# A change to a kernel

A Trainium2 kernel in raw Bass. Each change is traced through the code before it is run; then its result is given, and at the end why.

## The inputs

From the reference program:

~~~python
D_MODEL = 1024
BATCH = 1
SEQ = 512
DEPTH = 1
POOL_WINDOWS = (2, 4, 8, 16)
POOL_GROUPS = len(POOL_WINDOWS)
POOL_GROUP_W = 128
POOL_W = POOL_GROUPS * POOL_GROUP_W
N_HEADS = 8
HEAD_DIM = 64
N_KV_GROUPS = 2
HEADS_PER_GROUP = N_HEADS // N_KV_GROUPS
ATTN_W = N_HEADS * HEAD_DIM
KV_W = N_KV_GROUPS * HEAD_DIM
N_KV_SLOTS = 6
N_NSA_BRANCHES = 3
CMP_BLOCK = 32
CMP_STRIDE = 16
CMP_HIDDEN = 128
SEL_BLOCK = 64
N_SELECT = 16
WINDOW = 512
QUERY_CHUNK = 16
ROPE_THETA = 500000.0
ROT_DIM = HEAD_DIM // 4
N_MERGE = 2
D_FF = 2816
CONV_WIDTH = 3
IN_W = POOL_W + ATTN_W + N_KV_SLOTS * KV_W + N_HEADS * N_NSA_BRANCHES + N_MERGE * D_MODEL
RMS_EPS = 1e-6
NEG_INF = -1e30
SEL_FORCE = 1e9
DEPTH_2 = 2
CHUNK = 64
Q_BLOCK = 128
EPS = 1e-6
GLA_HEADS = 4
GLA_DK = 64
GLA_DV = 128
GLA_RANK = 16
GLA_TAU = 16.0
DSA_HEADS = 4
DSA_HD = 128
IDX_HEADS = 8
IDX_HD = 64
TOPK_MAX = 256
DIFF_HEADS = 4
DIFF_HD = 64
BR_W = 512
N_BRANCH = 3
N_IN = int(sum(SIZES))
F32 = jnp.float32
def setup_inputs(seed=0):
    out = dict(first_inputs(seed))
    for name, value in second_inputs(seed + 1).items():
        if name != "x":
            out[name + "_2"] = value
    return out
def setup_inputs(seed=0):
    import zlib
    import numpy as np
    out = dict(_drawn_inputs(seed))
    spreads = {}
    factors = {'q_norm_g': 8.0,
     'k_norm_g': 8.0,
     'conv_b': 8.0,
     'norm_g_2': 2.858,
     'gla_ba_2': 2.958,
     'gla_norm_g_2': 7.579,
     'dsa_qn_g_2': 8.0,
     'dsa_kn_g_2': 8.0,
     'diff_qn_g_2': 8.0,
     'diff_kn_g_2': 8.0,
     'diff_lq1_2': 3.294,
     'diff_lk1_2': 8.0,
     'diff_lk2_2': 8.0}
    for name, (base, spread) in spreads.items():
        noise = np.random.default_rng([zlib.crc32(name.encode()), seed]).standard_normal(out[name].shape)
        drawn = base * np.exp(spread * noise) if base else spread * noise
        out[name] = jnp.asarray(drawn.astype(out[name].dtype))
    for name, factor in factors.items():
        out[name] = (out[name] * factor).astype(out[name].dtype)
    return out
~~~

## The kernel

This version passes the check below. Parts that the changes do not touch are left out, as marked.

~~~python
from contextlib import ExitStack
import numpy as np
import concourse.bass as bass
from concourse import mybir
F32 = mybir.dt.float32
F32R = mybir.dt.float32r
BF16 = mybir.dt.bfloat16
I32 = mybir.dt.int32
ALU = mybir.AluOpType
ACT = mybir.ActivationFunctionType
AX = mybir.AxisListType
P = 128
S = 512
D = 1024
KT = D // P
# ... lines 16 to 25 left out
ROUNDS = (8, 8, 6)
# ... lines 27 to 29 left out
CHUNK = 2048
OFF = (0, 128, 384, 768)
STEP = 384
# ... lines 33 to 35 left out
SC_AT = (0, 128, 0, 0)
# ... lines 37 to 67 left out
def positions(sections):
    at, c, t = {}, 0, 0
    for name, n, per in sections:
        at[name] = (c, n, t, per)
# ... lines 72 to 75 left out
FOUR_BANKS = ("q", "bq", "bk", "bv", "cz")
IN_FOUR = [(i, half) for half in range(2) for i in range(QT)]
IN_TWO = [(2 * pair + i, half) for pair in range(2) for half in range(2) for i in range(2)]
# ... lines 79 to 81 left out
assert CHUNKS % 2 == 0
def section(name, l=None):
    if l is None:
        return POS1[name]
    c, n, t, per = POS2[name]
    return CHUNKS1 + CHUNKS2 * l + c, n, TILES1 + TILES2 * l + t, per
def two_block_kernel(nc, x_in, pos_in, w_in, vec_in, cst_in, msk_in, cmpw_in, small_in, out):
    with ExitStack() as ctx:
        def sb(name, shape, dt):
            return ctx.enter_context(nc.sbuf_tensor(name, shape, dt))
        def sem(name):
            return ctx.enter_context(nc.semaphore(name))
# ... lines 94 to 102 stand in the diff
        alr_f = sb("alr_f", [P, S], F32)
        pp = [ctx.enter_context(nc.psum_tensor(f"pp{i}", [P, S], F32)) for i in range(2)]
        ps = [ctx.enter_context(nc.psum_tensor(f"ps{i}", [P, S], F32)) for i in range(2)]
        pt = [ctx.enter_context(nc.psum_tensor(f"pt{i}", [P, S], F32)) for i in range(2)]
        po = [ctx.enter_context(nc.psum_tensor(f"po{i}", [P, S], F32)) for i in range(2)]
        def wv(at, *dims):
            n = int(np.prod(dims))
            v = work[:, at:at + n]
            if len(dims) == 2:
                v = v.rearrange("p (a b) -> p a b", a=dims[0])
            elif len(dims) == 3:
                v = v.rearrange("p (a b c) -> p a b c", a=dims[0], b=dims[1])
            return v
# ... lines 116 to 129 left out
        raw_in = [sem(f"raw_in{i}") for i in range(2)]
        w_hi, w_lo = sem("w_hi"), sem("w_lo")
        mm_done, a_free = sem("mm_done"), sem("a_free")
        evac = sem("evac")
# ... lines 134 to 144 left out
        inv_ready, inv_spread, t_ready = sem("inv_ready"), sem("inv_spread"), sem("t_ready")
        h_free, nrm_hi, nrm_lo = sem("h_free"), sem("nrm_hi"), sem("nrm_lo")
# ... lines 147 to 157 left out
        yp_hi = sem("yp_hi")
        pool_in, pool_mm, poolw_in = sem("pool_in"), sem("pool_mm"), sem("poolw_in")
# ... lines 160 to 165 stand in the diff
        y_ready, y_lo, m_lo = sem("y_ready"), sem("y_lo"), sem("m_lo")
        lam_in, lam_sum, lam_exp = sem("lam_in"), sem("lam_sum"), sem("lam_exp")
# ... lines 168 to 171 left out
        suf_done, decayed, kdec_ready = sem("suf_done"), sem("decayed"), sem("kdec_ready")
        u_done, state_ready, gla_o = sem("u_done"), sem("state_ready"), sem("gla_o")
# ... lines 174 to 180 stand in the diff
        ix_acc, x_kept = sem("ix_acc"), sem("x_kept")
        o_turned, o_sq, o_sum, o_gated = sem("o_turned"), sem("o_sq"), sem("o_sum"), sem("o_gated")
# ... lines 183 to 192 left out
        def pairs(eng, n, body, peel=False, first=0):
# ... lines 194 to 201 left out
        def act_conv(act, c, slot):
            act.wait_ge(raw_in[slot], (c - slot) * 8 + 16)
            nc.scalar.activation(whi[:, slot, :], wraw[:, slot, :], ACT.Copy).then_inc(w_hi, 1)
        def dve_conv(dve, c, slot):
            dve.wait_ge(w_hi, c + 1)
            nc.vector.tensor_tensor(wlo[:, slot, :], wraw[:, slot, :], whi[:, slot, :].bitcast(F32),
                                    ALU.subtract).then_inc(w_lo, 1)
        def three(out_ap, a, b, start, stop):
            (ah, al), (bh, bl) = a, b
            nc.tensor.matmul(out_ap, ah, bh, start=start, stop=False)
            nc.tensor.matmul(out_ap, ah, bl, start=False, stop=False)
            return nc.tensor.matmul(out_ap, al, bh, start=False, stop=stop)
        def high_first(pe, c, out_ap, steps, moving, start, stop):
            for n, (w, act_, ready) in enumerate(steps):
                ready()
# ... lines 217 to 219 left out
            pe.wait_ge(w_lo, c + 1)
            for n, (w, act_, _) in enumerate(steps):
# ... lines 222 to 224 left out
        def weights(slot, kt, cols):
            return [w[:, slot, 0:kt * cols].rearrange("p (k n) -> p k n", k=kt) for w in (whi, wlo)]
        def pe_tile(pe, t, par, product):
# ... lines 228 to 238 stand in the diff
                    wh, wl = weights(slot, kt, cols)
                    if late is not None and isinstance(j, int) and 2 * j + k == 0:
                        t = t0
                        for part in late:
                            for m in range(per):
                                if part is late[0]:
                                    pe.wait_ge(evac, t + m - 1)
                                if part is late[0] and m == 0 and name == "wout2":
                                    pe.wait_ge(w_lo, c + 1)
                                elif part is late[0] and m == 0:
                                    high_first(pe, c, pp[(par0 + k * per) % 2][:, :], [
                                        ((wh[:, x, 0:P], wl[:, x, 0:P]), (h[0][:, x, :], h[1][:, x, :]),
                                         lambda x=x: ready(x)) for x in part], False, True, False)
# ... lines 252 to 258 left out
                                if part is late[1]:
                                    last.then_inc(mm_done, 1)
                        continue
                    for m in range(per):
                        t = t0 + (2 * j + k) * per + m
                        def product(bank):
                            if m == 0:
                                return high_first(pe, c, bank[:, :], [
                                    ((wh[:, x, 0:P], wl[:, x, 0:P]), (h[0][:, x, :], h[1][:, x, :]),
                                     lambda x=x: ready(x) if ready is not None and late is None and k == 0 else None)
                                    for x in range(kt)], False, True, True)
                            for x in range(kt):
                                cc = slice(m * P, m * P + P)
                                last = three(bank[:, :], (wh[:, x, cc], wl[:, x, cc]),
                                             (h[0][:, x, :], h[1][:, x, :]), x == 0, x == kt - 1)
                            return last
# ... lines 275 to 279 left out
        def pe_tm(pe, name, l, cols):
            c0, n, t0, per = section(name, l)
            par0, slot0 = par_of(name, l)
            for k in range(n):
# ... lines 284 to 286 left out
                for i in range(QT):
                    def product(bank):
                        for x in range(KT):
                            tt = slice(i * P, i * P + P)
                            last = three(bank[:, 0:cols], (hhi[:, x, tt], hlo[:, x, tt]),
                                         (wh[:, x, 0:cols], wl[:, x, 0:cols]), x == 0, x == KT - 1)
                        return last
                    pe_tile(pe, t0 + k * per + i, (par0 + k * per + i) % 2, product)
        def pe_tile_part(pe, name, l, n, part, parts):
            c0, _, t0, per = section(name, l)
# ... lines 297 to 309 left out
        def par_of(name, l):
            c, _, t, _ = section(name, l)
            return t % 2, c % 2
        def act_tiles(act, name, l, evacuate, only=None):
            c0, n, t0, per = section(name, l)
            par0, slot0 = par_of(name, l)
            def body(j):
                for k in range(min(2, n)):
                    for m in range(per):
                        t = t0 + (2 * j + k) * per + m
                        act.wait_ge(mm_done, t + 1)
                        evacuate(pp[(par0 + k * per + m) % 2], (2 * j + k) * per + m, m).then_inc(evac, 1)
                    act_next(act, name, l, c0 + 2 * j + k, (slot0 + k) % 2)
            if only is not None:
                body(only)
            else:
                pairs(act, max(1, n // 2), body, peel=is_last(name, l))
# ... lines 327 to 331 left out
        def dve_next(dve, name, l, after=None):
            c0, n, t0, per = section(name, l)
            _, slot0 = par_of(name, l)
            def body(j):
                for k in range(min(2, n)):
                    if not is_last(name, l) or c0 + 2 * j + k + 2 < CHUNKS:
                        dve_conv(dve, c0 + 2 * j + k + 2, (slot0 + k) % 2)
                    if after is not None:
                        for m in range(per):
                            after((2 * j + k) * per + m, t0 + (2 * j + k) * per + m)
            pairs(dve, max(1, n // 2), body, peel=is_last(name, l))
# ... lines 343 to 352 left out
        def swap_tile(n):
            name, l, at = (("cmp", None, 1), ("up0", None, 3), ("iq", 0, 3), ("iq", 1, 3))[n]
            return section(name, l)[2] + at
        HALVES = slice(0, 256), slice(256, 512)
# ... lines 357 to 402 left out
        def pe_raw(pe, n, name, l, j, step, width=P):
            c0, _, t0, per = section(name, l)
# ... lines 405 to 472 left out
        def dve_normed(dve, n):
            if n >= 2:
                dve.wait_ge(inv_spread, n - 1)
            for k in range(KT):
                nc.vector.scalar_tensor_tensor(out=normed(n, k), in0=xT[:, k, :], scalar=gain(n, k), in1=ps[1][:, :],
                                               op0=ALU.mult, op1=ALU.mult).then_inc(t_ready, 1)
        def dve_swap(dve, n):
            for k in range(KT):
                dve.wait_ge(nrm_hi, KT * n + k + 1)
                nc.vector.tensor_tensor(hlo[:, k, :], normed(n, k), hhi[:, k, :].bitcast(F32),
                                        ALU.subtract).then_inc(nrm_lo, 1)
        def h_ready(pe, n):
            return lambda x: pe.wait_ge(nrm_lo, KT * n + x + 1)
# ... lines 486 to 499 left out
        ang, kk, both, pos_f = wv(6144, 40), wv(6208, 40), wv(6272, 80), wv(6400, QT + 1)
# ... lines 501 to 511 left out
        hidr = work[:, T + 6464:T + 6720].rearrange("p (g t n) -> p g t n", g=2, t=4)
        cp_f = work[:, T:T + 1024].rearrange("p (i g m) -> p i g m", i=4, g=2)
# ... lines 514 to 516 left out
        mg_f += [xT[:, j, :] for j in range(6)] + [alr_f[:, :], wv(11264, S)]
        v32 = xT[:, 6:8, :].rearrange("p a b -> p (a b)").rearrange("p (i n) -> p i n", i=QT)
        br_f = wv(10240, 2, S)
# ... lines 520 to 525 stand in the diff
        vr = [[rv(9216 + 1024 * b + 512 * y, 4, P) for y in range(2)] for b in range(2)]
        yr = [rv(0, 4, S), rv(2048, 4, S)]
        yp = [rv(5120, 4, S), rv(7168, 4, S)]
# ... lines 529 to 531 left out
        MW_X = (4, 5, 6, 7, 0, 1, 2, 3)
# ... lines 533 to 626 left out
        def pe_score_pair(pe, s, i):
            t, b, w, n, at = s // 2, s % 2, P * (i + 1), 8 * s + 2 * i, SC_AT[i]
# ... lines 629 to 640 left out
        def pe_mask_pair(bank, s, rows, at_mask):
            for g in range(2):
                for i in rows:
                    at = SC_AT[i] + i * P
# ... lines 645 to 678 left out
        def dve_scale_pair(dve, s, i0, i1):
            t, b = s // 2, s % 2
            dve.wait_ge(ex_done, 8 * s + 2 * i1)
            cols = slice(2 * i0, 2 * i1)
# ... lines 683 to 695 left out
        def pe_turn_pair(pe, s, kbs):
# ... lines 697 to 701 left out
            for g in range(2):
                if n >= 2:
                    pe.wait_ge((pt_hi, pt_lo)[g], n)
                for kb in kbs:
                    for i in range(kb, QT):
                        at = (i - kb) * P + (turn_at(kb) if len(kbs) > 1 else 0)
# ... lines 708 to 770 left out
        def copy_to(dst, func=ACT.Copy, **kw):
            return lambda bank, n, m: nc.scalar.activation(tile(dst, n), bank[:, :], func, **kw)
# ... lines 773 to 795 left out
        def pe_branch(pe, name, l, operand, ready, chunks=None, tiles=range(4)):
# ... lines 797 to 803 left out
                    def product(bank):
                        if m == 0:
                            return high_first(pe, c0 + k, bank[:, :], [
                                ((wh[:, x, 0:P], wl[:, x, 0:P]), (y[0][:, x, :], y[1][:, x, :]), lambda x=x: ready(k, x))
                                for x in range(4)], False, True, True)
                        for x in range(4):
                            cc = slice(m * P, m * P + P)
                            last = three(bank[:, :], (wh[:, x, cc], wl[:, x, cc]), (y[0][:, x, :], y[1][:, x, :]),
                                         x == 0, x == 3)
                        return last
# ... lines 814 to 845 left out
        def dve_add_x(dve, src, n, t):
            dve.wait_ge(evac, t + 1)
            nc.vector.tensor_tensor(tile(xT, n), tile(xT, n), tile(src, n), ALU.add).then_inc(x_ready, 1)
# ... lines 849 to 853 left out
        FF_ORDER = [([], []), ([], []), ([0], []), ([1], []), ([2], [3]), ([4], [5]), ([6], []), ([7], [])]
        def pe_tm_tile(pe, name, l, n, first=0, end=KT, ready=None):
# ... lines 856 to 870 left out
        def act_tm_tile(act, name, l, n, dst, func=ACT.Copy, convert=True):
# ... lines 872 to 883 left out
        def pe_wide(pe, name, l, p, first=0, end=4, ready=None):
# ... lines 885 to 903 left out
        def act_wide(act, name, l, i, dst, func=ACT.Copy):
# ... lines 905 to 1085 left out
        T_LAYER = 24
# ... lines 1087 to 1495 left out
        def dve_layer(dve, l):
# ... lines 1497 to 1695 left out
            else:
                c0, _, t0, _ = section("wout2", l)
# ... lines 1698 to 1724 left out
        def pool_layer(pool, l):
            p0 = PART1 + PART_LAYER * l
            v0 = U1 + 8 * l
# ... lines 1728 to 1732 left out
            def low_part(c):
                pool.wait_ge(w_hi, c + 1)
                nc.gpsimd.tensor_tensor(wlo[:, c % 2, :], wraw[:, c % 2, :], whi[:, c % 2, :].bitcast(F32),
                                        ALU.subtract).then_inc(w_lo, 1)
            c0 = section("bq", l)[0]
            pool.wait_ge(w_lo, c0 + 1)
            for k in range(-1, 12):
                low_part(c0 + k + 2)
                if k == 6:
                    pool.wait_ge(evac, section("bgate", l)[2])
# ... lines 1743 to 1747 left out
            pool.wait_ge(pv_done, v0 + 4)
# ... lines 1749 to 1767 left out
            pool.wait_ge(evac, section("agate", l)[2])
            for i in range(QT):
                nc.gpsimd.tensor_tensor(a_f[:, i, :], a_f[:, i, :], z_a[:, i, :], ALU.mult).then_inc(o_gated, 1)
            for x in range(KT):
                pool.wait_ge(part_hi, p0 + 9 + x + 1)
                nc.gpsimd.tensor_tensor(mr[1][:, x, :], merged[:, x, :], mr[0][:, x, :].bitcast(F32),
# ... lines 1774 to 1779 stand in the diff
        def act_ff(act, r, k):
# ... lines 1781 to 1786 stand in the diff
        def _(pe):
            pe.wait_ge(zeros_in, 1)
            zeros = hidr.rearrange("p g t n -> p (g t n)")
            for _ in range(6):
                nc.tensor.matmul(pt[0][:, 0:256], zeros[:, 0:P], zeros, start=True, stop=True)
            def front(n, x):
                wh, wl = weights(n // 2, KT, 256)
                cc = slice(n % 2 * P, n % 2 * P + P)
                bank = (po[0], po[1], pp[0], pp[1])[n]
                return three(bank[:, :], (wh[:, x, cc], wl[:, x, cc]), (hhi[:, x, :], hlo[:, x, :]), x == 0, x == KT - 1)
            banks = (po[0], po[1], pp[0], pp[1])
            first = [[(w[:, 0, n % 2 * P:n % 2 * P + P]) for w in weights(n // 2, KT, 256)] for n in range(4)]
# ... lines 1799 to 1819 left out
            for n in range(4):
                for x in range(4, KT):
# ... lines 1822 to 1825 left out
                    if n % 2 == 0 and x == 6:
                        pe.wait_ge(w_lo, 1 + n // 2)
                    last = front(n, x)
                last.then_inc(mm_done, 1)
# ... lines 1830 to 1881 left out
            c0, n, t0, per = section("nsag")
# ... lines 1883 to 1904 left out
            pe.wait_ge(evac, t0 + 1)
# ... lines 1906 to 1908 left out
            last.then_inc(small_done, 1)
            for s in range(PAIRS + 1):
                if s < PAIRS and s % 2 == 0:
                    pe.wait_ge(ring_in, s // 2 + 1)
                for i in range(QT):
# ... lines 1914 to 1929 left out
                    if s in (PAIRS - 3, PAIRS - 2) and i == 3:
# ... lines 1931 to 1933 left out
                        for b in range(2):
                            g = 2 * (s - PAIRS + 3) + b
                            nc.tensor.matmul(ps[b][:, :], poolw[:, g, :], u_f[:, g, :], start=True,
# ... lines 1937 to 1945 left out
                      lambda k, x: pe.wait_ge(yp_lo if k < 2 else y_lo, x + 1), range(1, 4))
            pe_fm(pe, "wout", None, mw, KT, 256, lambda x: pe.wait_ge(m_lo, x - 3) if x >= 4 else pe.wait_ge(m_lo2, x + 1),
                  late=(MW_X[0:4], MW_X[4:8]))
# ... lines 1949 to 1955 stand in the diff
                pe_layer(pe, l)
        @block.scalar
        def _(act):
# ... lines 1959 to 1961 left out
            def first_high(c, p):
                act.wait_ge(w_begun[c][p] if p < 3 else raw_in[c], 16)
                cols = slice(512 * p, 512 * p + 512)
                nc.scalar.activation(whi[:, c, cols], wraw[:, c, cols], ACT.Copy).then_inc(w_first, 1)
                if p == 3:
                    act.drain().then_inc(w_hi, 1)
            def first_x(k):
# ... lines 1969 to 1971 left out
                nc.scalar.activation(hhi[:, k, :], xT[:, k, :], ACT.Copy, scale=gain(0, k)).then_inc(xg_hi, 1)
# ... lines 1973 to 1980 left out
            c0, _, t0, _ = section("u")
            par0, slot0 = par_of("u", None)
            for n in range(4):
                act.wait_ge(mm_done, t0 + n + 1)
                nc.scalar.activation(u_f[:, n, :], (po[0], po[1], pp[0], pp[1])[n][:, :], ACT.Copy).then_inc(evac, 1)
# ... lines 1986 to 1993 left out
            c0, _, t0, _ = section("cmp")
            par0, slot0 = par_of("cmp", None)
            for n in range(2):
# ... lines 1997 to 1999 left out
                act.wait_ge(mm_done, t0 + n + 1)
# ... lines 2001 to 2045 left out
            c0, _, t0, _ = section("vsw")
# ... lines 2047 to 2071 left out
            c0, n, t0, per = section("mg")
# ... lines 2073 to 2122 left out
            c0, n, t0, per = section("merge1")
# ... lines 2124 to 2127 left out
            for k in range(1, n):
                for m in range(4):
                    tt = 4 * k + m
                    if tt in (4, 6):
                        at = 6144 if tt == 4 else 7424
# ... lines 2133 to 2147 left out
            act.dma_start(xT[:, :, :], x_in).then_inc(x_back, 16)
            act_out(act, "wout", None, prod_f, 1)
            for r in range(3):
# ... lines 2151 to 2156 stand in the diff
                        act_root(act, 1)
# ... lines 2158 to 2164 stand in the diff
                    nc.scalar.activation(vl_f[:, k, :], pp[1 - par0][:, :], ACT.Copy).then_inc(evac, 1)
                    if k == ROUNDS[r] - 1:
                        act_ff(act, r, k)
                    act_conv(act, c0 + k + 2, (c0 + k) % 2)
                    for j in first if k < ROUNDS[r] - 1 else []:
                        act_ff(act, r, j)
# ... lines 2171 to 2178 stand in the diff
                act_layer(act, l)
        def dve_cmp_factors(dve, cp):
            dve.wait_ge(cs_exp, 2)
            dve.wait_ge(kcd_ready, 2)
            nc.vector.tensor_reduce(csum, cp, AX.X, ALU.add)
# ... lines 2184 to 2186 left out
            gate = bass.AP(g_f.tensor, g_f.offset, [g_f.ap[0], [24, 4], [12, 2], [3, 4]])
# ... lines 2188 to 2190 left out
            first = csum[:, 0:8]
# ... lines 2192 to 2229 left out
        def dve_window(dve, g, w, span=1, end=None):
            src, bufs = u_f[:, g, :], [xT[:, 4, :], xT[:, 5, :]]
            cur = {1: src, 2: bufs[0], 4: bufs[1], 16: bufs[1]}[span]
            while span < (w if end is None else end):
                dst = bufs[0] if cur is not bufs[0] else bufs[1]
# ... lines 2235 to 2247 left out
        def _(dve):
# ... lines 2249 to 2255 left out
            for what, a, b in FRONT:
                if what == "w":
# ... lines 2258 to 2260 left out
                    cols = slice(512 * b, 512 * b + 512)
# ... lines 2262 to 2323 left out
            for x in range(4):
                lo_g, hi_g = col(V_ROPE + ROT * x, 8), col(V_ROPE + ROT * x + 8, 8)
                for y, (table, gain) in enumerate(((cos_t, lo_g), (sin_t, hi_g), (cos_t, hi_g), (sin_t, lo_g))):
                    if x == 0 or x >= 2:
                        dst = rope_t[(0, 3, 1, 2)[x]][y]
                    else:
                        dst = rope_t[3][y]
# ... lines 2331 to 2395 left out
            c0, n, t0, per = section("mg")
            _, slot0 = par_of("mg", None)
            for s in range(PAIRS + 1):
# ... lines 2399 to 2441 left out
                if s == PAIRS - 1:
                    for x in range(2, 4):
                        dve.wait_ge(yp_hi, x - 1)
                        nc.vector.tensor_tensor(yp[1][:, x, :], u_f[:, x, :], yp[0][:, x, :].bitcast(F32),
                                                ALU.subtract).then_inc(yp_lo, 1)
            dve_conv(dve, c0 + 9, (slot0 + 9) % 2)
            c0, n, t0, per = section("merge1")
            def merged_low(x):
                dve.wait_ge(part_hi, 8 + x + 1)
                nc.vector.tensor_tensor(mw[1][:, x, :], mg_f[x], mw[0][:, x, :].bitcast(F32), ALU.subtract).then_inc(m_lo2, 1)
# ... lines 2452 to 2464 left out
            for r in range(3):
                c0, n, t0, per = section(f"up{r}")
                if r == 0:
                    dve_conv(dve, c0 + 2, c0 % 2)
                    dve_normed(dve, 1)
                    dve_swap(dve, 1)
                    dve_conv(dve, c0 + 3, (c0 + 1) % 2)
                for k in range(ROUNDS[r]):
                    if r == 0 and k < 2:
                        dve.wait_ge(evac, t0 + 2 * k + 2)
                        for raw in (gp_f, vl_f):
                            nc.vector.tensor_tensor(raw[:, k, :], raw[:, k, :], ps[1][:, :], ALU.mult)
# ... lines 2477 to 2482 stand in the diff
                    nc.vector.scalar_tensor_tensor(out=y[:, 1:S], in0=gp[:, 0:S - 1], scalar=col(V_CONVW + FF_TILES + ft),
                                                   in1=y[:, 1:S], op0=ALU.mult, op1=ALU.add)
                    dve.drain()
                    nc.vector.scalar_tensor_tensor(out=y[:, 2:S], in0=gp[:, 0:S - 2], scalar=col(V_CONVW + ft),
# ... lines 2487 to 2503 stand in the diff
                dve_layer(dve, l)
        @block.gpsimd
        def _(pool):
            pool.dma_start(vec[:, 0:V_FFN], vec_in[:, 0:V_FFN]).then_inc(gain_in, 16)
            nc.gpsimd.memset(stat[:, 60:61], 1.0).then_inc(warm, 1)
            for k in range(1, 4):
                pool.wait_ge(sq_ready, 2 * k + 1)
                pool.drain()
                last = nc.gpsimd.tensor_tensor(squares(0, 0), squares(0, 0), squares(0, k), ALU.add)
# ... lines 2513 to 2523 left out
            pool.wait_ge(evac, section("vsw")[2] + 4)
# ... lines 2525 to 2539 left out
            for x in range(4):
                pool.wait_ge(part_hi, x + 1)
                nc.gpsimd.tensor_tensor(yn[1][:, x, :], q_f[:, x, :], yn[0][:, x, :].bitcast(F32),
                                        ALU.subtract).then_inc(y_lo, 1)
            for j, x in enumerate(MW_X[0:4]):
                pool.wait_ge(part_hi, 4 + j + 1)
                nc.gpsimd.tensor_tensor(mw[1][:, x, :], mg_f[x], mw[0][:, x, :].bitcast(F32),
# ... lines 2547 to 2555 stand in the diff
            for l in range(LAYERS):
                pool_layer(pool, l)
        assert len(set(stage_no.values())) == 1, stage_no
        @block.sync
        def _(sp):
            for what, a, b in FRONT[0:1] + FRONT[2:]:
                if what == "w":
                    sp.dma_start(wraw[:, a, 512 * b:512 * b + 512], w_in[a][:, 512 * b:512 * b + 512]
                                 ).then_inc(w_begun[a][b] if b < 3 else raw_in[a], 16)
# ... lines 2565 to 2570 left out
            with sp.Fori(1, CHUNKS // 2) as j:
                for k in range(2):
                    sp.wait_ge(w_lo, 2 * j + k - 1)
                    sp.dma_start(wraw[:, k, :], w_in[bass.ds(2 * j + k, 1)].rearrange("a p n -> p (a n)")
                                 ).then_inc(raw_in[k], 16)
            for k in range(3):
                sp.wait_ge(x_ready, 5 * KT + 2 * k + 2)
                sp.dma_start(out[:, 2 * k:2 * k + 2, :], xT[:, 2 * k:2 * k + 2, :]).then_inc(out_done, 16)
            sp.wait_ge(x_ready, 5 * KT + 7)
            sp.dma_start(out[:, 6, :], xT[:, 6, :]).then_inc(out_done, 16)
            sp.wait_ge(x_half, 4)
            sp.dma_start(out[:, 7, HALVES[0]], xT[:, 7, HALVES[0]]).then_inc(out_done, 16)
            sp.wait_ge(x_ready, 6 * KT)
            sp.dma_start(out[:, 7, HALVES[1]], xT[:, 7, HALVES[1]]).then_inc(out_done, 16)
# ... lines 2585 to 2588 left out
def _stream(a):
    chunks = []
# ... lines 2591 to 2612 left out
    for m, half in ((a["w_pool_out"][0], 0), (a["w_pool_out"][0], 1), (nsa_out, 1), (nsa_out, 0)):
        put(m[:, 512 * half:512 * half + 512])
    columns(a["w_out"][0])
    up, down = a["w_up"][0], a["w_down"][0]
    first = 0
# ... lines 2618 to 2649 left out
def _vectors(a):
    v = np.zeros((P, NVEC), np.float32)
    def cols(at, x):
# ... lines 2653 to 2712 left out
    for at in (0, 32, 64):
# ... lines 2714 to 2735 left out
~~~

## The check

Each version is built for the chip and then run in the instruction-level simulator with its race detector on. The run must end, and the outputs must be finite and agree with the reference within bounds. A version can fail by a data race, a semaphore race, a deadlock, NaN or inf, wrong values, a read of memory that it has not written, or a refusal by the build. The simulator fills memory that was never written with NaN and refuses most reads of bytes that still belong to an earlier tile. The race detector takes semaphore waits and drains, with what follows from them, as order. Queue order serves between TensorE's matmuls and transposes, except in the row-tile case below; on another engine it does not order a compute instruction's write after an earlier compute instruction's read, whatever the distance. It also counts as data races, when nothing orders them, two engines on one PSUM bank and 32-partition quadrant, reads included; two matmuls from different row tiles of one tiling mode into one bank and quadrant; and two Pool instructions in which different Q7 cores both read or both write the same 16 partitions, the cores being counted from each operand's start partition. A wait on an engine's compute instruction covers its earlier compute instructions. Most reads of SBUF or PSUM bytes last written under another tensor's name are refused, padding included.

## Change 1, to the kernel above

~~~diff
--- before.py
+++ after.py
@@ -94,9 +94,17 @@
         xT = sb("xT", [P, KT, S], F32)
         hhi, hlo = sb("hhi", [P, KT, S], F32R), sb("hlo", [P, KT, S], F32R)
         wraw = sb("wraw", [P, 2, CHUNK], F32)
-        whi, wlo = sb("whi", [P, 2, CHUNK], F32R), sb("wlo", [P, 2, CHUNK], F32R)
+        whi = sb("whi", [P, 2, CHUNK], F32R)
+        wlo_at = nc.sbuf_base
+        wlo = sb("wlo", [P, 2, CHUNK], F32R)
+        split_at = nc.sbuf_base
         split = sb("split", [P, 11328], F32R)
+        work_at = nc.sbuf_base
         work = sb("work", [P, 15360], F32)
+        assert nc.sbuf_base - work_at == 4 * 15360 and work_at - split_at == 4 * 11328 and split_at - wlo_at == 8 * CHUNK
+        wlo_f = nc.alloc_sbuf_tensor_at("wlo_f", [P, 2, CHUNK], F32, offset=wlo_at)
+        split_f = nc.alloc_sbuf_tensor_at("split_f", [P, 11328], F32, offset=split_at)
+        work_r = nc.alloc_sbuf_tensor_at("work_r", [P, 15360], F32R, offset=work_at)
         vec, cst, msk = sb("vec", [P, NVEC], F32), sb("cst", [P, NCST], F32), sb("msk", [P, NMSK], BF16)
         stat = sb("stat", [P, 64], F32)
         nst = sb("nst", [P, 240], F32)
@@ -160,6 +168,8 @@
         part_hi = sem("part_hi")
         ff_conv, ff_sig, ff_prod, ff_hi = sem("ff_conv"), sem("ff_sig"), sem("ff_prod"), sem("ff_hi")
         ff_lo = sem("ff_lo")
+        sum_made, sum_high, sum_low, a_split = sem("sum_made"), sem("sum_high"), sem("sum_low"), sem("a_split")
+        seven_done, seven_kept, seven_read = sem("seven_done"), sem("seven_kept"), sem("seven_read")
         iw_turned, iw_kept = sem("iw_turned"), sem("iw_kept")
         ix_parts, ix_done, ix_relu = sem("ix_parts"), sem("ix_done"), sem("ix_relu")
         x_ready = sem("x_ready")
@@ -174,7 +184,7 @@
         out_done = sem("out_done")
         tm_squared, tm_summed, tm_root, tm_fin = sem("tm_squared"), sem("tm_summed"), sem("tm_root"), sem("tm_fin")
         tq_done, tk_done, tk_hi, q_out = sem("tq_done"), sem("tk_done"), sem("tk_hi"), sem("q_out")
-        small_done, g_tm_out = sem("small_done"), sem("g_tm_out")
+        small_done = sem("small_done")
         kr_ready, kc_out, vz_in = sem("kr_ready"), sem("kc_out"), sem("vz_in")
         t_done, t_hi, t_lo = sem("t_done"), sem("t_hi"), sem("t_lo")
         ln_sq, ln_sum, ln_rt, ln_fin = sem("ln_sq"), sem("ln_sum"), sem("ln_rt"), sem("ln_fin")
@@ -228,11 +238,11 @@
             if not (isinstance(t, int) and t < 2):
                 pe.wait_ge(evac, t - 1)
             product(pp[par]).then_inc(mm_done, 1)
-        def pe_fm(pe, name, l, h, kt, cols, ready=None, late=None, only=None, first=0):
+        def pe_fm(pe, name, l, h, kt, cols, ready=None, late=None, only=None, first=0, chunks=2):
             c0, n, t0, per = section(name, l)
             par0, slot0 = par_of(name, l)
             def body(j):
-                for k in range(min(2, n)):
+                for k in range(min(chunks, n)):
                     slot = (slot0 + k) % 2
                     c = c0 + 2 * j + k
                     pe.wait_ge(w_hi, c + 1)
@@ -520,6 +530,21 @@
         prod_f = wv(8192, KT, S)
         gp_f, vl_f, dn_f = wv(0, KT, S), wv(4096, KT, S), wv(8192, KT, S)
         cv_f, sg_f = wv(12288, 2, S), wv(13312, 2, S)
+        def four(buffer, at, n):
+            return buffer[:, at:at + 4 * n].rearrange("p (a b) -> p a b", a=4)
+        t_at = [(split_f, split, 8192 + 1024 * i) for i in range(3)] + [(work, work_r, 14336)]
+        t_f, t_lo_r = [four(f, at, 256) for f, _, at in t_at], [four(r, at, 256) for _, r, at in t_at]
+        t_hi_r = [four(work_r, 8192 + 1024 * i, 256) for i in range(4)]
+        raw_q, hi_q, lo_q, low_f = [[[w[:, 1, :].rearrange("p (k n) -> p k n", k=KT)[:, 4 * x:4 * x + 4, P * m:P * m + P]
+                                      for x in range(2)] for m in range(2)] for w in (wraw, whi, wlo, wlo_f)]
+        s_f = [low_f[1][0]] + [four(work, 4096 + 512 * (2 * i + 1), P) for i in range(1, 4)]
+        s_lo_r = [lo_q[1][0]] + [four(work_r, 4096 + 512 * (2 * i + 1), P) for i in range(1, 4)]
+        s_hi_r = [hi_q[1][0]] + [four(work_r, 4096 + 512 * 2 * i, P) for i in range(1, 4)]
+        S_ORDER = (1, 0, 3, 2)
+        bank_1, bank_2, bank_3, bank_4, bank_5, bank_6 = (b[:, 0:256] for b in (pt[0], pt[1], ps[0], ps[1], po[1], po[0]))
+        bank_7 = bank_1
+        def seven_no(r, k):
+            return (0, 0, ROUNDS[1] // 2)[r] + k // 2
         pt_r = [[rv(2560 * b + TRI * y, TRI) for y in range(2)] for b in range(2)]
         qr = [[rv(5120 + 1024 * b + 512 * y, 512) for y in range(2)] for b in range(2)]
         kr = [[rv(7168 + 1024 * b + 512 * y, 512) for y in range(2)] for b in range(2)]
@@ -1774,6 +1799,100 @@
                                         ALU.subtract).then_inc(m_lo, 1)
             if l == LAYERS - 1:
                 stage_end(pool, "pool")
+        def pe_seven(pe, r, k):
+            name = f"up{r}"
+            c, n = section(name)[0] + k, seven_no(r, k)
+            pe.wait_ge(w_hi, c + 1)
+            pe.wait_ge(a_split, n + 1)
+            if n == 0:
+                pe.wait_ge(sum_low, 4)
+            else:
+                pe.wait_ge(seven_read, n)
+            first, second = slice(0, 256), slice(256, 512)
+            def quarter(m, x):
+                return hi_q[m][x], lo_q[m][x]
+            def tokens(x, half):
+                return hhi[:, 4 * x:4 * x + 4, half], hlo[:, 4 * x:4 * x + 4, half]
+            def product(bank, w, h):
+                for x in range(4):
+                    last = three(bank, (w[0][:, x, :], w[1][:, x, :]), (h[0][:, x, :], h[1][:, x, :]), x == 0, x == 3)
+                return last
+            product(bank_1, quarter(0, 0), tokens(0, first)).then_inc(seven_done, 1)
+            product(bank_2, quarter(0, 1), tokens(1, first)).then_inc(seven_done, 1)
+            pe.wait_ge(sum_low, 3 * n + 4 + 1)
+            product(bank_6, (s_hi_r[1], s_lo_r[1]), (t_hi_r[1], t_lo_r[1])).then_inc(seven_done, 1)
+            pe.wait_ge(sum_low, 3 * n + 4 + 2)
+            product(bank_5, (s_hi_r[0], s_lo_r[0]), (t_hi_r[0], t_lo_r[0])).then_inc(seven_done, 1)
+            pe.wait_ge(sum_low, 3 * n + 4 + 3)
+            product(bank_3, (s_hi_r[3], s_lo_r[3]), tokens(1, second)).then_inc(seven_done, 1)
+            pe.wait_ge(w_lo, c + 1)
+            pe.wait_ge(seven_kept, n + 1)
+            product(bank_7, (s_hi_r[2], s_lo_r[2]), (t_hi_r[2], t_lo_r[2])).then_inc(seven_done, 1)
+            product(bank_4, quarter(1, 1), (t_hi_r[3], t_lo_r[3])).then_inc(mm_done, 2)
+        def act_keep(act, r, k):
+            act.wait_ge(seven_done, 6 * seven_no(r, k) + 1)
+            nc.scalar.activation(gp_f[:, k, HALVES[1]], bank_1, ACT.Copy).then_inc(seven_kept, 1)
+        def act_quarters(act, c):
+            act.wait_ge(raw_in[1], (c - 1) * 8 + 16)
+            both = [w[:, 1, :].rearrange("p (k n) -> p k n", k=KT)[:, :, 0:P] for w in (whi, wraw)]
+            nc.scalar.activation(*both, ACT.Copy)
+            nc.scalar.activation(hi_q[1][1], raw_q[1][1], ACT.Copy).then_inc(w_hi, 1)
+        def act_sum_parts(act, r, k):
+            for j, i in enumerate(S_ORDER):
+                act.wait_ge(sum_made, 4 * seven_no(r, k) + 4 + 4)
+                nc.scalar.activation(s_hi_r[i], s_f[i], ACT.Copy).then_inc(sum_high, 1)
+        def act_down(act, r):
+            c0, n, t0, per = section(f"down{r}")
+            par0, slot0 = par_of(f"down{r}", None)
+            for k in range(n):
+                for m in range(per):
+                    t = t0 + per * k + m
+                    act.wait_ge(mm_done, t + 1)
+                    nc.scalar.activation(gp_f[:, per * k + m, :], pp[(par0 + m) % 2][:, :], ACT.Copy).then_inc(evac, 1)
+                if k < n - 1:
+                    act_conv(act, c0 + k + 2, (slot0 + k) % 2)
+                else:
+                    act_quarters(act, c0 + k + 2)
+        def dve_down(dve, r):
+            c0, n, t0, per = section(f"down{r}")
+            slot0 = par_of(f"down{r}", None)[1]
+            for k in range(n):
+                if k < n - 1:
+                    dve_conv(dve, c0 + k + 2, (slot0 + k) % 2)
+                for m in range(per):
+                    dve_add_x(dve, gp_f, per * k + m, t0 + per * k + m)
+        def dve_quarters(dve, c):
+            dve.wait_ge(w_hi, c + 1)
+            both = [w[:, 1, :].rearrange("p (k n) -> p k n", k=KT)[:, :, 0:P] for w in (wlo, wraw, whi)]
+            nc.vector.tensor_tensor(both[0], both[1], both[2].bitcast(F32), ALU.subtract)
+            nc.vector.tensor_tensor(lo_q[1][1], raw_q[1][1], hi_q[1][1].bitcast(F32), ALU.subtract).then_inc(a_split, 1)
+        def dve_sum_parts(dve, r, k):
+            for j, i in enumerate(S_ORDER):
+                dve.wait_ge(sum_high, 4 * seven_no(r, k) + 4 + j + 1)
+                nc.vector.tensor_tensor(s_lo_r[i], s_f[i], s_hi_r[i].bitcast(F32), ALU.subtract
+                                        ).then_inc(sum_low if j < 3 else w_lo, 1)
+        def pool_weight_sums(pool, r, k):
+            name = f"up{r}"
+            c0, _, t0, _ = section(name)
+            pool.wait_ge(raw_in[1], (c0 + k - 1) * 8 + 16)
+            pool.wait_ge(mm_done, t0 + 2 * (k - 1))
+            (a11, a12), (a21, a22) = raw_q
+            nc.gpsimd.tensor_tensor(s_f[0], a21, a22, ALU.add).then_inc(sum_made, 1)
+            pool.drain()
+            nc.gpsimd.tensor_tensor(s_f[1], s_f[0], a11, ALU.subtract).then_inc(sum_made, 1)
+            nc.gpsimd.tensor_tensor(s_f[2], a11, a21, ALU.subtract).then_inc(sum_made, 1)
+            pool.drain()
+            nc.gpsimd.tensor_tensor(s_f[3], a12, s_f[1], ALU.subtract).then_inc(sum_made, 1)
+        def pool_tokens(pool):
+            pool.wait_ge(t_ready, 2 * KT)
+            h_f = wv(8192, KT, S)
+            (b11, b12), (b21, b22) = [[h_f[:, 4 * x:4 * x + 4, half] for half in HALVES] for x in range(2)]
+            nc.gpsimd.tensor_tensor(t_f[0], b12, b11, ALU.subtract).then_inc(sum_made, 1)
+            pool.drain()
+            nc.gpsimd.tensor_tensor(t_f[1], b22, t_f[0], ALU.subtract).then_inc(sum_made, 1)
+            nc.gpsimd.tensor_tensor(t_f[2], b22, b12, ALU.subtract).then_inc(sum_made, 1)
+            pool.drain()
+            nc.gpsimd.tensor_tensor(t_f[3], t_f[1], b21, ALU.subtract).then_inc(sum_made, 1)
         def act_sigmoid(act, r, k):
             act.wait_ge(ff_conv, sum(ROUNDS[:r]) + k + 1)
             nc.scalar.activation(sg_f[:, k % 2, :], cv_f[:, k % 2, :], ACT.Sigmoid).then_inc(ff_sig, 1)
@@ -1781,6 +1900,29 @@
             n = sum(ROUNDS[:r]) + k
             act.wait_ge(ff_prod, n + 1)
             nc.scalar.activation(mr[0][:, k, :], gp_f[:, k, :], ACT.Copy).then_inc(ff_hi, 1)
+        def act_up_pair(act, r, k):
+            c0, _, t0, _ = section(f"up{r}")
+            par0 = par_of(f"up{r}", None)[0]
+            if k == 0:
+                act.wait_ge(x_ready, KT * (r + 1))
+            act.wait_ge(mm_done, t0 + 2 * k + 1)
+            nc.scalar.activation(gp_f[:, k, :], pp[par0][:, :], ACT.Copy).then_inc(evac, 1)
+            act_sum_parts(act, r, k + 1)
+            act_sigmoid(act, r, k)
+            act.wait_ge(mm_done, t0 + 2 * k + 2)
+            nc.scalar.activation(vl_f[:, 0, :], pp[1 - par0][:, :], ACT.Copy).then_inc(evac, 1)
+            act_keep(act, r, k + 1)
+            act_conv(act, c0 + k + 2, (c0 + k) % 2)
+            act_ff(act, r, k)
+            act_sigmoid(act, r, k + 1)
+            if k + 2 == ROUNDS[r]:
+                act_ff(act, r, k + 1)
+            act.wait_ge(mm_done, t0 + 2 * k + 4)
+            if k + 2 == ROUNDS[r]:
+                act_conv(act, c0 + k + 3, (c0 + k + 1) % 2)
+            else:
+                act_quarters(act, c0 + k + 3)
+                act_ff(act, r, k + 1)
         FRONT = (("w", 0, 0), ("x", 0, 1), ("w", 1, 0), ("x", 1, 2), ("w", 0, 1), ("w", 1, 1), ("x", 2, 4),
                  ("w", 0, 2), ("x", 4, 6), ("w", 0, 3), ("x", 6, 8), ("w", 1, 2), ("w", 1, 3))
         @block.tensor
@@ -1949,7 +2091,12 @@
             for j in range(4):
                 pe_raw(pe, 1, "up0", None, j, j)
             for r in range(3):
-                pe_fm(pe, f"up{r}", None, h, KT, 256, h_ready(pe, 1) if r == 0 else None, first=(r == 0))
+                if r == 0:
+                    pe_fm(pe, "up0", None, h, KT, 256, h_ready(pe, 1), first=1)
+                else:
+                    for k in range(0, ROUNDS[r], 2):
+                        pe_fm(pe, f"up{r}", None, h, KT, 256, only=k // 2, chunks=1)
+                        pe_seven(pe, r, k + 1)
                 pe_fm(pe, f"down{r}", None, mr, ROUNDS[r], 256,
                       lambda x: pe.wait_ge(ff_lo, FF[r] + x + 1), late=(range(ROUNDS[r] - 2), range(ROUNDS[r] - 2, ROUNDS[r])))
             for l in range(LAYERS):
@@ -2151,6 +2298,10 @@
                 c0, n, t0, per = section(f"up{r}")
                 par0 = par_of(f"up{r}", None)[0]
                 for k in range(ROUNDS[r]):
+                    if r > 0:
+                        if k % 2 == 0:
+                            act_up_pair(act, r, k)
+                        continue
                     act.wait_ge(mm_done, t0 + 2 * k + 1)
                     nc.scalar.activation(gp_f[:, k, :], pp[par0][:, :], ACT.Copy).then_inc(evac, 1)
                     if r == 0 and k == 0:
@@ -2158,7 +2309,7 @@
                     if r == 0 and k == 1:
                         for x in range(KT):
                             act_swap(act, 1, x)
-                    first, then = FF_ORDER[k] if r == 0 else ([k], [])
+                    first, then = FF_ORDER[k]
                     for j in first:
                         act_sigmoid(act, r, j)
                     act.wait_ge(mm_done, t0 + 2 * k + 2)
@@ -2171,8 +2322,13 @@
                     for j in then:
                         act_sigmoid(act, r, j)
                         act_ff(act, r, j)
+                if r == 0:
+                    act.wait_ge(nrm_lo, 2 * KT)
+                    act.wait_ge(sum_made, 4)
+                    for i in range(4):
+                        nc.scalar.activation(t_hi_r[i], t_f[i], ACT.Copy).then_inc(sum_high, 1)
                 if r < 2:
-                    act_tiles(act, f"down{r}", None, copy_to(dn_f))
+                    act_down(act, r)
                 else:
                     act_out(act, "down2", None, dn_f, 2)
             for l in range(LAYERS):
@@ -2477,6 +2633,26 @@
                         dve.drain()
                     ft = sum(ROUNDS[:r]) + k
                     y, gp = cv_f[:, k % 2, :], gp_f[:, k, :]
+                    vl = vl_f[:, k if r == 0 else k % 2, :]
+                    seven = r > 0 and k % 2 == 1
+                    if r > 0 and not seven:
+                        dve_quarters(dve, c0 + k + 1)
+                    if seven:
+                        n = seven_no(r, k)
+                        (g0, g1), (v0, v1) = [[f[:, half] for half in HALVES] for f in (gp, vl)]
+                        dve.wait_ge(seven_kept, n + 1)
+                        dve.wait_ge(seven_done, 6 * n + 2)
+                        nc.vector.tensor_tensor(g0, g1, bank_2, ALU.add)
+                        dve_conv(dve, c0 + k + 1, (c0 + k + 1) % 2)
+                        dve.wait_ge(seven_done, 6 * n + 3)
+                        nc.vector.tensor_tensor(v0, g1, bank_6, ALU.add)
+                        dve.drain()
+                        dve.wait_ge(seven_done, 6 * n + 4)
+                        nc.vector.tensor_tensor(g1, v0, bank_5, ALU.add)
+                        dve.drain()
+                        dve.wait_ge(seven_done, 6 * n + 5)
+                        nc.vector.tensor_tensor(g1, g1, bank_3, ALU.add).then_inc(evac, 1)
+                        dve.drain()
                     dve.wait_ge(evac, t0 + 2 * k + 1)
                     nc.vector.tensor_scalar(y, gp, col(V_CONVW + 2 * FF_TILES + ft), None, ALU.mult)
                     dve.drain()
@@ -2487,17 +2663,32 @@
                                                    in1=y[:, 2:S], op0=ALU.mult, op1=ALU.add)
                     dve.drain()
                     nc.vector.tensor_scalar(y, y, col(V_CONVB + ft), None, ALU.add).then_inc(ff_conv, 1)
+                    if seven:
+                        dve.wait_ge(seven_done, 6 * n + 6)
+                        nc.vector.tensor_tensor(v0, v0, bank_7, ALU.add)
+                        dve.drain()
+                        nc.vector.tensor_tensor(v1, v0, bank_5, ALU.add).then_inc(evac, 1)
+                        dve.wait_ge(mm_done, t0 + 2 * k + 2)
+                        nc.vector.tensor_tensor(v0, v0, bank_4, ALU.subtract).then_inc(seven_read, 1)
+                    elif r > 0:
+                        dve_sum_parts(dve, r, k + 1)
                     dve.wait_ge(evac, t0 + 2 * k + 2)
                     dve.drain()
-                    nc.vector.tensor_tensor(gp, y, vl_f[:, k, :], ALU.mult)
+                    nc.vector.tensor_tensor(gp, y, vl, ALU.mult)
                     dve.drain()
                     dve.wait_ge(ff_sig, ft + 1)
                     nc.vector.tensor_tensor(gp, gp, sg_f[:, k % 2, :], ALU.mult).then_inc(ff_prod, 1)
-                    if r > 0 or k in (0, 1, 3, 5, 6, 7):
-                        c = c0 + k + 2 if r > 0 else c0 + (4, 5, 0, 6, 0, 7, 8, 9)[k]
+                    if r > 0 and k == ROUNDS[r] - 1:
+                        dve_conv(dve, c0 + k + 2, (c0 + k) % 2)
+                    if r == 0 and k in (0, 1, 3, 5, 6, 7):
+                        c = c0 + (4, 5, 0, 6, 0, 7, 8, 9)[k]
                         dve_conv(dve, c, c % 2)
+                if r == 0:
+                    for i in range(4):
+                        dve.wait_ge(sum_high, i + 1)
+                        nc.vector.tensor_tensor(t_lo_r[i], t_f[i], t_hi_r[i].bitcast(F32), ALU.subtract).then_inc(sum_low, 1)
                 if r < 2:
-                    dve_next(dve, f"down{r}", None, lambda n, t: dve_add_x(dve, dn_f, n, t))
+                    dve_down(dve, r)
                 else:
                     dve_out(dve, "down2", None, dn_f, 2)
             for l in range(LAYERS):
@@ -2547,9 +2738,14 @@
                                         ALU.subtract).then_inc(m_lo, 1)
             nc.gpsimd.memset(alr_f[0:32, :], 1.0)
             pool_squares(pool, 1)
+            pool_tokens(pool)
             for r in range(3):
                 for k in range(ROUNDS[r]):
                     n = sum(ROUNDS[:r]) + k
+                    if r > 0 and k == 0:
+                        pool_weight_sums(pool, r, 1)
+                    if r > 0 and k % 2 == 1 and k < ROUNDS[r] - 1:
+                        pool_weight_sums(pool, r, k + 2)
                     pool.wait_ge(ff_hi, n + 1)
                     nc.gpsimd.tensor_tensor(mr[1][:, k, :], gp_f[:, k, :], mr[0][:, k, :].bitcast(F32),
                                             ALU.subtract).then_inc(ff_lo, 1)
~~~

### Trace

1. Hunks in order.
- Aliases `wlo_f`, `split_f` (F32) and `work_r` (F32R) over `wlo`, `split`, `work`; no new space.
- New semaphores `sum_made/high/low`, `a_split`, `seven_done/kept/read`; `g_tm_out` dropped.
- `pe_fm` gains `chunks`.
- Views: `t_f`/`t_lo_r` at split 8192–11264 and work 14336–15360; `t_hi_r` at work_r 8192–12288; `s_*` in slot 1 of whi/wlo and work 5120–8192; banks pt0, pt1, ps0, ps1, po1, po0, with `bank_7 = bank_1`.
- New helpers `pe_seven` through `pool_tokens`, then `act_up_pair`.
- PE: for r>0, even chunks use `pe_fm`, odd chunks use `pe_seven`.
- ACT: pair loop, `t_hi_r` copies, `act_down` writing `gp_f` in place of `dn_f`.
- DVE: seven-product combination, `t_lo_r`, `dve_down`.
- Pool: token sums and weight sums.

2. Algebra. S1=a21+a22, S2=S1−a11, S3=a11−a21, S4=a12−S2. T1=b12−b11, T2=b22−T1, T3=b22−b12, T4=T2−b21. The banks hold P1=a11·b11, P2=a12·b21, P6=S2·T2, P5=S1·T1, P3=S4·b22, P7=S3·T3, P4=a22·T4. DVE forms g0=P1+P2, v0=P1+P6, g1=v0+P5+P3, v0+=P7, v1=v0+P5, v0−=P4. These are the four Winograd quarters, so in program order the values are right.

3. Names. Is any byte read under a name other than its last writer's?
- `s_f[0]` is written by Pool as `wlo_f` and read as `wlo_f` by Pool, ACT and DVE. DVE then rewrites it as `wlo`, the name PE reads.
- `s_f[1..3]` and `t_f[3]` go work → work_r the same way; `t_f[0..2]` go split_f → split.
- `dve_quarters` writes columns 0:128 of all eight k plus quarter [1][1]; `s_lo_r[0]` fills [1][0]. Slot 1 is complete.
- `vl_f[:, 0:2]` is 4096–5120, below `s_hi_r[1]` at 5120.
- The positions of `mr` and `normed`, and the layers' later reads of `work` and `split`, are left out.

No printed read crosses names.

4. Sum counters. `sum_made` is 4 after the tokens and 4n+8 after seven n: n=0 gives 8, n=4 (r=2, k=1) gives 24, n=6 gives 32. `act_sum_parts` waits for that full count. `sum_low` is 4 after the tokens, then rises 3 per seven in `S_ORDER` 1, 0, 3. PE's waits 3n+5, +6, +7 stand before S2, S1, S4. S3's low part raises `w_lo`, which PE waits for before `bank_7`. `seven_done` takes six increments per seven; the seventh product raises `mm_done` by 2. The Trainium skill, "Trainium Kernel Development and Optimization", gives 1 as the compute increment; it does not say that the build refuses 2. This stays an open possibility.

5. Chunk counters. Let c0 be up1's first chunk; the seven code assumes slot 1, so c0 even (the section table is left out).
- `w_hi`: `act_down` gives down0's chunks +2, +3, then c0, then quarters of c0+1. Pair k gives c0+k+2 and c0+k+3.
- `w_lo`: `dve_down` reaches c0, `dve_sum_parts` gives c0+1, the seven's `dve_conv` gives c0+2. At k=7 both c0+8 and c0+9 are converted.

Each counter gets one increment per chunk, in order. The DMA into `wraw` slot 1 waits for the `w_lo` of S3, which follows `sum_high` and so all four Pool reads; the raw buffer is safe.

6. Slot 1 and S buffers against the previous PE reads. Pool waits `mm_done, t0 + 2 * (k - 1)`: for k=1 that is t0 (down finished), for k=3 it is t0+4 (seven 0 finished). `act_quarters` follows `mm_done, t0 + 2 * k + 4` or the last down tile. `dve_quarters` follows `w_hi`. The `t_hi_r` copies overwrite `h_f` only after `nrm_lo` 16 and `sum_made` 4. Pool's dependent sums have `pool.drain()` between them. All of these are ordered.

7. `gp_f` reuse. `act_down` writes after `mm_done`, and PE's late parts wait `ff_lo` for every x, so Pool's reads are done. The next round waits `x_ready, KT * (r + 1)`: 16 and 24. This fits the final 6·KT: wout 8, down0 16, down1 24, down2 32, layers 40 and 48. `vl_f[:, 0, :]` is rewritten after `act_ff(k-2)` has waited for `ff_prod`.

8. In up1 and up2 `evac` now has two producers. Can a wait be met by the wrong increment? ACT gives t0+1 and t0+2. DVE waited for t0+2 at k=0, then gives t0+3 and t0+4. ACT's next increment follows `act_ff(act, r, k + 1)`, whose `ff_prod` comes after DVE's second increment. The order is fixed, so there is no semaphore race.

9. PSUM. ACT reads pt0 after `seven_done` 6n+1; PE rewrites it after `seven_kept` n+1; DVE reads it after 6n+6. Each DVE bank read follows a wait that covers its product, and `bank_4` waits on `mm_done`. The next seven waits `seven_read, n`, which covers DVE's earlier bank reads. For n=0, `sum_low` 4 covers round 0's `ps[1]` reads. Each DVE operation has one PSUM input and Pool has none, as the Trainium skill, "PSUM — Partial Sum Buffer", requires.

10. Deadlock, r=1, pair 0. Pool's sums need chunk c0+1 and `mm_done` t0, both reachable. ACT goes evac, sum parts, sigmoid(0), evac, keep, conv, ff(0), sigmoid(1). DVE goes quarters, conv taps, sum parts, product, seven. PE needs `a_split`, `sum_low`, `w_lo` and `seven_kept`, and no PE result that any of them waits for comes after PE's own wait for it. In pair 2, Pool's sums for k=3 precede its `ff_hi` wait but need only t0+4 and chunk c0+3. The last pair replaces quarters with `act_conv`. No cycle appears.

11. DVE neighbours in the seven, first half. `g0 = g1 + bank_2` and `v0 = g1 + bank_6` read g1; a drain precedes the write of g1; further drains precede `g1 += bank_3` and the convolution's read. This half is ordered.

12. Second half, first reached at r=1, k=1:
`nc.vector.tensor_tensor(v1, v0, bank_5, ALU.add).then_inc(evac, 1)`
`dve.wait_ge(mm_done, t0 + 2 * k + 2)`
`nc.vector.tensor_tensor(v0, v0, bank_4, ALU.subtract).then_inc(seven_read, 1)`
The first reads v0 (work 4608–4864) and the last writes it. No drain lies between them. Does the wait supply the order? `mm_done` t0+4 comes from the `bank_4` product, whose waits in `pe_seven` are `w_hi` c+1, `a_split` n+1, `w_lo` c+1, `seven_kept` n+1, `sum_low` and, for n > 0, `seven_read` n; none follows this `evac` increment. The wait `evac, t0 + 2 * k + 2` and its drain come only after the write. The check states that queue order off TensorE does not order a write after an earlier read. The pair is therefore unordered, in each of the seven sevens.

13. Weighing. Values, counters, banks and printed names close, and no cycle was found. A build refusal of the increment by 2, or a name clash in omitted lines, is possible but not shown. The write to v0 after its unguarded read is present on every schedule, and is met at r=1, k=1, before any layer code runs. The run is expected to stop there with a data race in SBUF.

Verdict before the run: it fails with a data race (chance of passing: 20 in 100).

### Result

The version passed the check. It also gave the right result on a Trainium2 chip.

## Why change 1 passed

A near version failed with a data race:

~~~text
RaceCondition: Single-core race (core 0)
WRITE(wlo) without proper synchronization with prior op READ(wlo_f_49) which is Pool instruction #58, but this WRITE is only synchronized with Pool instructions through #57.
Prior Instruction I-17324 :  PL TensorTensor out=[dt.float32@work_set+5632:[[15360, 128], [1, 512]]] in=[dt.float32@wlo_f_49_set+2176:[[4096, 128], [256, 4], [1, 128]], dt.float32@wraw_set+2048:[[4096, 128], [256, 4], [1, 128]]] op=AluOpType.subtract  update:S[sum_made]++1
[cut]
~~~

From that version to this one (the hunks that bear on the fault; 6 others are left out):

~~~diff
--- before.py
+++ after.py
@@ -541,6 +541,7 @@
         s_lo_r = [lo_q[1][0]] + [four(work_r, 4096 + 512 * (2 * i + 1), P) for i in range(1, 4)]
         s_hi_r = [hi_q[1][0]] + [four(work_r, 4096 + 512 * 2 * i, P) for i in range(1, 4)]
-        S_ORDER = (0, 1, 3, 2)
-        bank_x, bank_w, bank_y = (b[:, 0:256] for b in (pt[0], pt[1], po[0]))
+        S_ORDER = (1, 0, 3, 2)
+        bank_1, bank_2, bank_3, bank_4, bank_5, bank_6 = (b[:, 0:256] for b in (pt[0], pt[1], ps[0], ps[1], po[1], po[0]))
+        bank_7 = bank_1
         def seven_no(r, k):
             return (0, 0, ROUNDS[1] // 2)[r] + k // 2
@@ -1843,5 +1840,5 @@
         def act_sum_parts(act, r, k):
             for j, i in enumerate(S_ORDER):
-                act.wait_ge(sum_made, 4 * seven_no(r, k) + 4 + i + 1)
+                act.wait_ge(sum_made, 4 * seven_no(r, k) + 4 + 4)
                 nc.scalar.activation(s_hi_r[i], s_f[i], ACT.Copy).then_inc(sum_high, 1)
         def act_down(act, r):
~~~

The weakest place is the in-place split. `s_lo_r[i]` occupies the bytes of `s_f[i]`, and Pool reads `s_f[0]` and `s_f[1]` again for later sums. By the check's rule, a write must follow a wait that covers every earlier read on another engine.

The message's Pool instruction is `nc.gpsimd.tensor_tensor(s_f[1], s_f[0], a11, ALU.subtract)`. Its output `work_set+5632` is 4096 + 3·512, and `wlo_f` +2176 is slot 1 (2048) plus column 128. The message is cut before the write to `wlo`; the first printed write to those bytes after Pool's sums is `s_lo_r[0]` in `dve_sum_parts`. In the near version `S_ORDER = (0, 1, 3, 2)` and the wait `4 * seven_no(r, k) + 4 + i + 1` let that write follow 4n+5, the first sum only: #57 covered, #58 not.

Here `act.wait_ge(sum_made, 4 * seven_no(r, k) + 4 + 4)` covers all four sums, and `sum_high` passes that order to DVE. The new `S_ORDER` alone would leave `s_lo_r[1]` unordered against the read in `a12 - s_f[1]` (not run).

The v0 pair has no drain between its read and its write, and the `mm_done` wait between them does not cover the read, yet the detector did not report it. Nothing printed shows why. The second instruction reads and writes the same elements in place, but that this is the reason is a guess; no run isolates it. The Trainium skill, "VectorE: DVE Perf Modes", warns of same-engine read-after-write, and `dve.drain()` precedes both reads of v0.

The trace in hindsight. Step 13 went wrong in expecting the detector to report the pair of step 12: "The pair is therefore unordered, in each of the seven sevens." Step 12's reading of the code holds: the `mm_done` wait does not follow the `evac` increment, and 4608–4864 is right. The trace assumed that the rule on a write after a read applies unchanged when the writer, `nc.vector.tensor_tensor(v0, v0, bank_4, ALU.subtract)`, reads those same elements on the same queue. The check's wording supports the step, and no printed line closes the pair. The in-place form was the only visible hint; step 13 treated the race as certain.

Step 4 noted that `act_sum_parts` "waits for that full count" but no step asked whether DVE's overwrite of `s_f[0]` and `s_f[1]` follows Pool's later reads, which was the real risk. Step 4's open point is settled: the build accepted `then_inc(mm_done, 2)`.

To carry over. Where a buffer is overwritten in place through an alias by one engine, list every later read of it on the producing engine and check that the wait counts up to the last reader, not to the writer. A VectorE in-place update that follows a VectorE read of the same elements was not reported here, so it is weak ground for forecasting a race.
